# A change to a kernel

A Trainium2 kernel in raw Bass. Each change is traced through the code before it is run; then its result is given, and at the end why.

## The inputs

From the reference program:

~~~python
D_MODEL = 1024
BATCH = 1
SEQ = 256
DEPTH = 1
ATTN_HEADS = 6
ATTN_HEAD_DIM = 64
ATTN_WIDTH = ATTN_HEADS * ATTN_HEAD_DIM
MOBA_BLOCK = 256
MOBA_TOPK = 3
MOBA_QUERY_CHUNK = 64
SSD_HEADS = 6
SSD_HEAD_DIM = 64
SSD_WIDTH = SSD_HEADS * SSD_HEAD_DIM
SSD_GROUPS = 2
SSD_STATE = 128
SSD_CONV = 4
SSD_CHUNK = 128
XBC_WIDTH = SSD_WIDTH + 2 * SSD_GROUPS * SSD_STATE
POOL_WINDOWS = (2, 4, 8, 16)
POOL_GROUPS = len(POOL_WINDOWS)
POOL_GROUP_DIM = 64
POOL_WIDTH = POOL_GROUPS * POOL_GROUP_DIM
MIX_WIDTH = ATTN_WIDTH + SSD_WIDTH + POOL_WIDTH
IN_PROJ_WIDTH = 3 * ATTN_WIDTH + SSD_WIDTH + XBC_WIDTH + SSD_HEADS + POOL_WIDTH
FFN_HIDDEN = ((8 * D_MODEL // 3 + 255) // 256) * 256
NORM_EPS = 1e-6
NEG_INF = -1e30
CTX_LEN = 256
GRID_W = 64
N_HEADS = 8
HEAD_DIM = 64
D_ATTN = N_HEADS * 2 * HEAD_DIM
D_HYENA = D_MODEL
SHORT_CONV = 3
FILTER_EMB = 33
FILTER_ORDER = 64
DECAY_TARGET = 1e-2
FAST_DECAY_PCT = 0.3
SLOW_DECAY_PCT = 1.5
D_FF = 2816
ROPE_THETA = 10000.0
def setup_inputs(seed=0):
    out = dict(first_inputs(seed))
    for name, value in second_inputs(seed + 1).items():
        if name != "x":
            out[name + "_2"] = value
    return out
def setup_inputs(seed=0):
    import zlib
    import numpy as np
    out = dict(_drawn_inputs(seed))
    spreads = {}
    factors = {'conv_b': 3.688,
     'b_ada_2': 3.528,
     'norm_g_2': 4.758,
     'hy_conv_b_2': 8.0,
     'filt_b1_2': 6.502,
     'filt_b2_2': 5.885,
     'filt_b3_2': 4.794,
     'filt_freq_2': 8.0,
     'lambda_k1_2': 8.0,
     'subln_g_2': 8.0}
    for name, (base, spread) in spreads.items():
        noise = np.random.default_rng([zlib.crc32(name.encode()), seed]).standard_normal(out[name].shape)
        drawn = base * np.exp(spread * noise) if base else spread * noise
        out[name] = jnp.asarray(drawn.astype(out[name].dtype))
    for name, factor in factors.items():
        out[name] = (out[name] * factor).astype(out[name].dtype)
    return out
~~~

## The kernel

This version passes the check below. Parts that the changes do not touch are left out, as marked.

~~~python
from contextlib import ExitStack
import numpy as np
import concourse.bass as bass
from concourse import mybir
F32 = mybir.dt.float32
F32R = mybir.dt.float32r
ALU = mybir.AluOpType
ACT = mybir.ActivationFunctionType
AX = mybir.AxisListType
P = 128
D = 1024
KD = D // P
T = 256
FH = 2816
KH = FH // P
RAW = 5
HL = 3
BANKS = 4
# ... lines 19 to 21 left out
NT1 = 3
# ... lines 23 to 43 left out
def constants():
# ... lines 45 to 62 left out
    axis, half, i = p // 32 % 2, p // 16 % 2, p % 16
# ... lines 64 to 90 left out
    return dict(consts=c, rcount=rcount, rope=rope, dft=dft, filt_z=zt, decay=np.ascontiguousarray(decay))
# ... lines 92 to 96 left out
TURNED_IN = (2, 7)
TURNS = {
    "sq": dict(mix1=8, ffn1=4, pre2c=8, pre2x=8, post2=16, rows2=8, rows3=4),
# ... lines 100 to 109 stand in the diff
SQ1, PART1, ROOT1, INV1 = 96, 100, 102, 104
SQX, SQG, PARTX, ROOTX, INVX, TMPX = 106, 110, 114, 118, 122, 126
SQY, SQR, PARTY, ROOTY, INVY = 128, 136, 144, 152, 192
# ... lines 113 to 115 left out
PARTS2 = ((0, 0), (0, 1), (0, 2), (0, 3), (1, 0), (1, 1), (1, 2), (1, 3))
PAIRS2X, PAIRS2C = ((0, 1), (4, 1), (2, 4), (3, 4)), ((0, 1), (2, 1), (4, 1), (6, 1))
VALUES_IN = (5, 4, 5)
# ... lines 119 to 124 stand in the diff
SPECTRA_BANKS, BY_SCALAR = (5, 6, 1, 3, 5, 6, 1, 3), (4, 5)
SPECTRUM_AT = (10, 12, 14, 16)
GATE_AT = (0, 1, 4, 5, 2, 3, 6, 7)
# ... lines 128 to 130 left out
def since(kind, m):
    turns = list(TURNS[kind])
    return sum(TURNS[kind][t] for t in turns[:turns.index(m)])
class Slab:
    def __init__(self, name, j, src, at, kt, cols, k0, first, last, bank, oc):
        self.name, self.j, self.src, self.at, self.kt, self.cols = name, j, src, at, kt, cols
        self.k0, self.first, self.last, self.bank, self.oc = k0, first, last, bank, oc
# ... lines 138 to 154 left out
def plan():
    st = {"in1": stage_slabs("in1", N_IN1 - 1, banks=(0, 1))}
    for x in st["in1"]:
        x.j += 1
        x.bank = IN_BANKS[x.j]
# ... lines 160 to 162 left out
    st["up1"] = stage_slabs("up1", 2 * KH)
    st["down1"] = row_slabs_of("down1", KH)
    st["up2"] = stage_slabs("up2", 2 * KH, cols=2 * T)
    st["down2"] = half_slabs_of("down2", KH // 2)
    st["q2"] = stage_slabs("q2", banks=(0, 2))
    st["hy_x1"] = stage_slabs("hy_x1", banks=(1, 3))
    st["k2"] = stage_slabs("k2", cols=2 * T)
    st["v2"] = stage_slabs("v2", cols=2 * T)
    for name in WOVEN[:-1]:
        st[name] = stage_slabs(name, banks=(0, 1))
    for name in ("hy_out", "da_out"):
# ... lines 174 to 179 stand in the diff
        work += st[name]
    st["mixed"] = [x for pair in zip(st["q2"], st["hy_x1"]) for x in pair]
    work += st["mixed"]
    for name in ("k2", "v2") + WOVEN + ("da_out", "o2", "up3", "down3"):
        work += st[name]
    rides = {}
    for n in range(12):
        rides["up1", 3 * n + 5] = [n]
# ... lines 188 to 213 left out
def build(nc, d, out):
    st, work, ring = plan()
    with ExitStack() as ctx:
        def keep(name, shape, dt=F32):
            return ctx.enter_context(nc.sbuf_tensor(name, shape, dt))
        def place(at, name, shape, dt=F32):
            with ExitStack() as held:
                if at:
                    held.enter_context(nc.sbuf_tensor(f"below_{name}", [P, at // 4], F32))
                return held.enter_context(nc.sbuf_tensor(name, shape, dt))
        names = {}
        def sem(name):
            if name not in names:
                names[name] = ctx.enter_context(nc.semaphore(name))
            return names[name]
        KB = 1024
# ... lines 230 to 243 left out
        rinv = keep("rinv", [P, T])
        rtmp = keep("rtmp", [P, T])
        raw = keep("raw", [P, RAW, D])
        hi = keep("hi", [P, HL, D], F32R)
        lo = keep("lo", [P, HL, D], F32R)
        hsd = place(0, "hsd", [P, 2, 2 * D])
        spec_im = place(0, "spec_im", [P, KD, 2 * T])
        nl = keep("nl", [P, KD, 2 * T], F32R)
        proj = place(0, "proj", [P, KD, 2 * T])
        ygx = place(0, "ygx", [P, 2, D])
        nh = keep("nh", [P, KD, 2 * T], F32R)
        x_, c_ = slice(0, T), slice(T, 2 * T)
# ... lines 256 to 279 left out
        H = place(0, "H", [P, 2, KH, 2, T], F32R)
        sg = place(88 * KB, "sg", [P, 2, 2 * T])
# ... lines 282 to 314 left out
        pT2 = [place(at * KB, f"pT2_{n}", [P, 4, P]) for n, at in enumerate((90, 104))]
        dft = place(92 * KB, "dft_s", [P, 16, P])
        cvt = place(100 * KB, "cvt", [P, 4, T])
# ... lines 318 to 323 stand in the diff
        xgr = place(0, "xgr", [P, 2, D])
        squares = place(100 * KB, "squares", [P, 2, 512])
        diag = place(105 * KB, "diag", [P, 2, P])
# ... lines 327 to 340 left out
        ps = ctx.enter_context(nc.psum_tensor("ps", [P, 8, 512], F32))
# ... lines 342 to 349 left out
        hi_done, lo_done, slab_used = sem("hi_done"), sem("lo_done"), sem("slab_used")
        ada_used = sem("ada_used")
        bank_free = [sem(f"bank_free{b}") for b in range(BANKS)]
        block = ctx.enter_context(nc.Block())
# ... lines 354 to 364 stand in the diff
            return mod[:, 8 * q + k, s:s + 1]
        def gain_of(m, k):
            row = ["pre2x", "pre2c", "post2x", "post2c", "mod2x", "mod2c", "post_mix2", "pre3",
# ... lines 368 to 370 left out
        def _(sp):
            def load_x(half):
                w = slice(4 * half, 4 * half + 4)
# ... lines 374 to 390 left out
            for b, (tt, at, n) in enumerate(OUT_PARTS[:-1]):
                w = slice(at, at + n)
                sp.wait_ge(sem("x"), since("x", "rows3") + b + 1)
# ... lines 394 to 396 left out
        def _(pool):
# ... lines 398 to 400 left out
            def step(ins):
                nonlocal n
                n += 1
                ins.then_inc(sem("pool_step"), 1)
                pool.wait_ge(sem("pool_step"), n)
# ... lines 406 to 412 left out
            pool.wait_ge(slab_used, 2)
            pool.dma_start(cvec[:, :, :], d["cvec"]).then_inc(sem("c_landed"), 16)
            pool.wait_ge(sem("nh"), since("nh", "mix1") + KD)
            pool.wait_ge(sem("nl"), since("nl", "mix1") + KD)
# ... lines 417 to 444 left out
                    .then_inc(sem("xg_pool"), 1)
# ... lines 446 to 448 left out
            pool.wait_ge(sem("nl"), since("nl", "ffn1") + TURNS["nl"]["ffn1"])
# ... lines 450 to 486 left out
            pool.wait_ge(sem("hl_done"), 2 * KH)
# ... lines 488 to 498 left out
            pool.wait_ge(slab_used, st["down2"][-1].s + 1)
            pool.dma_start(rope[:, :, :], d["rope"]).then_inc(sem("rope_landed"), 16)
            pool.wait_ge(sem("gain_rows_landed"), 96)
            pool.wait_ge(slab_used, st["k2"][0].s + 1)
            pool.wait_ge(sem("kf_copied"), 6)
            pool.wait_ge(sem("kf_moved"), 2)
            pool.wait_ge(bank_free[3], st["down2"][-1].uses[3] + 1)
# ... lines 506 to 513 left out
            for x in st["hy_v"]:
                pool.wait_ge(bank_free[x.bank], x.use + 1)
                pool.tensor_tensor(u[:, x.j, :], u[:, x.j, :], cvt[:, x.j % 4, :], ALU.mult)\
                    .then_inc(sem("u_ready"), 1)
            for g in range(4):
# ... lines 519 to 526 left out
                if ft:
                    pool.wait_ge(sem("re_summed"), g + 1)
                    pool.wait_ge(sem("yf_ready"), g + 1)
                    for m, y in enumerate((proj, spec_im)):
# ... lines 531 to 533 left out
                        pool.tensor_tensor(high, low, high, ALU.subtract).then_inc(sem("folded"), 1)
            pool.wait_ge(sem("o2_ready"), 2 * HEADS2)
            pool.dma_start(gain_rows[:, :, :].rearrange("p n d -> p (n d)"),
                           gain_flat[3 * D:6 * D].unsqueeze(0).broadcast_to([P, 3 * D]))\
                .then_inc(sem("gain_rows_landed"), 16)
            pool.wait_ge(sem("gain_rows_landed"), 112)
            for b in range(2):
                w = slice(b * 512, b * 512 + 512)
# ... lines 542 to 547 stand in the diff
            def split(s):
                if s >= len(work):
                    return
                x = work[s]
                r, h, n = x.g % RAW, s % HL, x.kt * P
                act.wait_ge(raw_landed[r], 16 * (x.g // RAW) + 16)
                if s >= HL:
                    act.wait_ge(slab_used, s - HL + 1)
                act.activation(hi[:, h, 0:n], raw[:, r, 0:n], ACT.Copy).then_inc(hi_done, 1)
            def prime(n, func):
                act.activation(idle[:, n:n + 1], cc("one"), func)
            def got(x):
# ... lines 560 to 566 stand in the diff
                                   bias=0.0 if x.name == "up1" else small[:, SHIFT3 + q % 2:SHIFT3 + q % 2 + 1])\
                       .then_inc(sem("gate_open"), 1)
                elif x.j % 2 == 0:
                    if not q:
                        split(x.s + HL)
                    act.wait_ge(slab_used, x.s + 1)
                    if q >= 2:
                        act.wait_ge(sem("hl_done"), base + q - 1)
                    act.activation(sg[:, q % 2, 0:x.cols], got(x), ACT.Silu)\
                       .then_inc(bank_free[x.bank], 1)
                    if q:
                        split(x.s + HL)
                else:
                    split(x.s + HL)
                    act.wait_ge(bank_free[x.bank], x.use + 1)
                    act.activation(hidden(x, q, 0), gate_tile(x, q), ACT.Copy).then_inc(sem("hh_done"), 1)
            def feed(name):
# ... lines 584 to 589 stand in the diff
            def row_square(m, n, col, src, to=None):
                if n >= (2 if to is None else 1):
                    act.wait_ge(sem("sq"), since("sq", m) + n - (1 if to is None else 0))
                act.activation(squares[:, n % 2, :] if to is None else to, src, ACT.Square,
                               accum_out=small[:, col:col + 1]).then_inc(sem("sq"), 1)
            def row_root(m, n, parts, squared, col, part, to):
                act.wait_ge(sem("acc"), since("acc", m) + parts)
                act.wait_ge(sem("sq"), since("sq", m) + squared)
                act.activation(small[:, to:to + 1], small[:, col:col + 1], ACT.Sqrt,
                               scale=1.0 / D, bias=small[:, part:part + 1]).then_inc(sem("root"), 1)
            def bank_done(x, b, done):
                if b < 3:
                    act.wait_ge(sem("rows_done"), done + b + 1)
                else:
                    act.wait_ge(slab_used, x.s + 1)
            def pieces_rounded(m, between):
                if m == "pre3":
                    act.wait_ge(slab_used, st["o2"][-1].s + 1)
                    act.activation(nh[:, :, T:T + 2], mod[:, 6 * KD:7 * KD, 0:1].broadcast_to([P, KD, 2]), ACT.Copy)\
                       .then_inc(sem("nh"), 1)
# ... lines 610 to 613 left out
                       .then_inc(sem("nh"), 1)
# ... lines 615 to 618 left out
            def root(m, to=None, src=None, bias="eps"):
                act.wait_ge(sem("stat"), since("stat", m) + TURNS["stat"][m])
                act.activation(rtmp[:, :] if to is None else to, ps[:, STAT, 0:T] if src is None else src,
                               ACT.Sqrt, scale=1.0 / D, bias=cc(bias)).then_inc(sem("root"), 1)
# ... lines 623 to 625 left out
            for k in range(KD):
# ... lines 627 to 629 left out
                   .then_inc(sem("nh"), 1)
                if k == 3:
# ... lines 632 to 634 left out
                    act.activation(hi[:, 0, 0:512], raw[:, 0, 0:512], ACT.Copy).then_inc(sem("hi_half"), 1)
                    act.activation(hi[:, 0, 512:D], raw[:, 0, 512:D], ACT.Copy).then_inc(hi_done, 1)
# ... lines 637 to 643 left out
            def exps(t):
                for qt, (a, b) in enumerate(((0, 128), (128, 384))):
                    act.wait_ge(sem("nmax_ready"), 2 * t + qt + 1)
                    for h in range(2):
                        o = 4 * t + 2 * qt + h
                        act.activation(prob[:, t % 2, h, a:b], prob[:, t % 2, h, a:b], ACT.Exp,
                                       bias=small[:, 2 + o:3 + o], accum_out=small[:, 14 + o:15 + o])\
# ... lines 651 to 656 left out
            def turned(t):
                act.wait_ge(sem("pt_ready"), t + 1)
                act.activation(pT[:, t % 2, :, :], ps[:, 6:8, 0:384], ACT.Copy).then_inc(sem("pt_copied"), 1)
            def mixed_heads(t):
                act.wait_ge(sem("o1_ready"), t + 1)
                act.activation(nh[:, t, c_], ps[:, STAT, 0:T], ACT.Copy).then_inc(sem("o1_hi"), 1)
            for x in st["in1"]:
# ... lines 664 to 674 left out
                if p == 2:
# ... lines 676 to 682 left out
                    act.activation(dtA[0:6, 3, :], dtA[0:6, 3, :], ACT.Ln, bias=cc("one")[0:6, :])\
                       .then_inc(sem("dt_step"), 1)
                if 1 <= p <= 7:
                    j = p - 1
# ... lines 687 to 693 stand in the diff
                if p == 7:
                    act.wait_ge(sem("dte_arg"), 1)
                    act.activation(small[:, 64:70], small[:, 64:70], ACT.Exp).then_inc(sem("dte_ready"), 1)
# ... lines 697 to 701 left out
                if p == 9:
                    act.wait_ge(sem("conv1_done"), 7)
                    for w in (slice(0, NT1), slice(NT1, 7)):
                        act.activation(cT[:, w, :], cT[:, w, :], ACT.Silu).then_inc(sem("cT_ready"), 1)
# ... lines 706 to 710 left out
                if p == 11:
                    act.wait_ge(sem("ssd_made"), 2)
                    act.activation(btok[:, :, :], ps[:, STAT, 0:256].rearrange("p (g n) -> p g n", g=2),
                                   ACT.Copy).then_inc(sem("btok_copied"), 1)
                    act.wait_ge(sem("seg_ready"), 12)
                    act.activation(seg[:, :, :], seg[:, :, :], ACT.Exp).then_inc(sem("decay1_ready"), 1)
                if p == 13:
                    act.wait_ge(sem("ssd_made"), 4)
                    act.activation(prev[:, :], ps[:, 5, 0:384], ACT.Copy).then_inc(sem("prev_copied"), 1)
# ... lines 720 to 731 left out
                if p == 17:
                    act.wait_ge(sem("ystat_ready"), 1)
                    act.activation(yroot[:, :, :], streams(ps[:, 5, :]), ACT.Sqrt, scale=1.0 / 192,
                                   bias=cc("eps")).then_inc(sem("root_ready"), 1)
# ... lines 736 to 740 left out
                if p == 18:
                    for t in range(3):
                        act.wait_ge(sem("ymix_ready"), t + 1)
                        act.activation(nh[:, 3 + t, c_], yssd[:, t, :], ACT.Copy).then_inc(sem("ymix_hi"), 1)
# ... lines 745 to 810 left out
                    act.wait_ge(sem("xg_pool"), 2 + b + 1)
# ... lines 812 to 828 left out
            for k in range(KD):
                act.wait_ge(sem("piece_made"), since("piece_made", "pre2x") + k // 2 + 1)
                act.activation(nh[:, k, x_], ps[:, 4 + k // 2, k % 2 * T:k % 2 * T + T], ACT.Identity,
                               bias=shift_of("pre2x", k)).then_inc(sem("nh"), 1)
# ... lines 833 to 835 left out
                act.wait_ge(sem("rinv"), since("rinv", "pre2x") + 3 + b // 2)
# ... lines 837 to 852 left out
                act.wait_ge(sem("rinv"), since("rinv", "post2") + NORMS2.index((1, tt)) + 1)
# ... lines 854 to 856 left out
            def operand_pair(m, n, pairs, bank, cols):
                k0, gap = pairs[n]
                act.wait_ge(sem("piece_made"), since("piece_made", m) + n + 1)
                for j in range(2):
                    k = k0 + gap * j
                    act.activation(xv[:, k, :], ps[:, bank, j * T:j * T + T], ACT.Identity, scale=gain_of(m, k),
                                   bias=shift_of(m, k)).then_inc(sem("xg"), 1)
                act.wait_ge(sem("xg"), since("xg", m) + 2 * n + 2)
                act.activation(nh[:, k0:k0 + gap + 1:gap, cols], xv[:, k0:k0 + gap + 1:gap, :], ACT.Copy)\
                   .then_inc(sem("nh"), 1)
# ... lines 867 to 934 left out
                   .then_inc(sem("conv_mid"), 1)
# ... lines 936 to 987 left out
            for name in WOVEN:
                for x in st[name]:
# ... lines 990 to 1026 left out
                    if p == 34:
                        act.wait_ge(sem("oss_ready"), 2 * HEADS2)
                        act.activation(small[:, 208:224], small[:, 192:208], ACT.Sqrt, scale=1.0 / P,
                                       bias=cc("eps")).then_inc(sem("root_ready"), 1)
# ... lines 1031 to 1074 left out
            act.wait_ge(sem("x"), since("x", "rows3") + len(OUT_PARTS))
            act.dma_start(out[:, tt, at:at + n], xtok[:, tt, at:at + n]).then_inc(sem("out_landed"), 16)
        @block.vector
        def _(dve):
            n = 0
            def step(ins):
                nonlocal n
                n += 1
                ins.then_inc(sem("dve_step"), 1)
                return n
            def after(k):
                dve.wait_ge(sem("dve_step"), k)
# ... lines 1087 to 1099 left out
            def split(s):
                if s >= len(work):
                    return
                x = work[s]
                for m, g in x.chunks:
                    modulation(m, g)
                r, h, w = x.g % RAW, s % HL, x.kt * P
                dve.wait_ge(hi_done, s + 1)
                dve.tensor_tensor(lo[:, h, 0:w], raw[:, r, 0:w], hi[:, h, 0:w].bitcast(F32),
                                  ALU.subtract).then_inc(lo_done, 1)
            def got(x):
                return ps[:, x.bank, 0:x.cols]
            def up(x):
                q, base = x.j // 2, PAIRS[x.name]
# ... lines 1114 to 1120 stand in the diff
                        step(dve.tensor_copy(small[:, SHIFT3 + q % 2:SHIFT3 + q % 2 + 1], ps[:, x.bank, T:T + 1]))
                    dve.tensor_tensor(sg[:, q % 2, 0:T], ps[:, x.bank, x_], rinv[:, :], ALU.mult)\
                       .then_inc(bank_free[x.bank], 1)
                if x.name == "up3" and x.j % 2:
                    dve.wait_ge(slab_used, x.s + 1)
                    t, b = sg[:, q % 2, T:2 * T], small[:, SHIFT3 + 2 + q % 2:SHIFT3 + 3 + q % 2]
                    step(dve.tensor_copy(b, ps[:, x.bank, T:T + 1]))
                    k = step(dve.tensor_tensor(t, ps[:, x.bank, x_], rinv[:, :], ALU.mult))
                    after(k)
                    dve.wait_ge(sem("gate_open"), KH + q + 1)
                    dve.scalar_tensor_tensor(sg[:, q % 2, x_], t, b, sg[:, q % 2, x_], ALU.add, ALU.mult)\
                       .then_inc(bank_free[x.bank], 1)
                elif x.j % 2:
                    g = st[x.name][x.j - 1]
                    if x.name == "up1":
                        dve.wait_ge(sem("gate_open"), q + 1)
                    else:
                        dve.wait_ge(bank_free[g.bank], g.use + 1)
                    dve.wait_ge(slab_used, x.s + 1)
                    dve.tensor_tensor(sg[:, q % 2, 0:x.cols], sg[:, q % 2, 0:x.cols], got(x), ALU.mult)\
                       .then_inc(bank_free[x.bank], 1)
                if x.name == "up2" or x.j:
                    split(x.s + HL)
                if x.j % 2:
                    dve.wait_ge(sem("hh_done"), base + q + 1)
                    dve.tensor_tensor(hidden(x, q, 1), gate_tile(x, q), hidden(x, q, 0).bitcast(F32),
                                      ALU.subtract).then_inc(sem("hl_done"), 1)
            def reciprocal(m, to, src):
                dve.wait_ge(sem("root"), since("root", m) + 1)
                dve.reciprocal(to, src).then_inc(sem("rinv"), 1)
            def remainder(m, src, k, cols):
                dve.wait_ge(sem("nh"), since("nh", m) + k + 1)
                dve.scalar_tensor_tensor(nl[:, k, cols], src[:, k, :], shift_of(m, k), nh[:, k, cols].bitcast(F32),
                                         ALU.add, ALU.subtract).then_inc(sem("nl"), 1)
# ... lines 1155 to 1158 left out
            def row_inverse(m, n, col, to):
                dve.wait_ge(sem("root"), since("root", m) + n + 1)
                dve.reciprocal(small[:, to:to + 1], small[:, col:col + 1]).then_inc(sem("rinv"), 1)
            def piece(t, b):
                return t[:, b // 2, b % 2 * 512:b % 2 * 512 + 512]
            def bank_done(x, b, done):
                if b < 3:
                    dve.wait_ge(sem("rows_done"), done + b + 1)
                else:
                    dve.wait_ge(slab_used, x.s + 1)
            def taken(x, b, done):
                bank_done(x, b, done)
                dve.tensor_tensor(piece(xr, b), piece(xr, b), ps[:, b, :], ALU.add).then_inc(bank_free[b], 1)
# ... lines 1172 to 1180 left out
                dve.wait_ge(sem("rinv"), since("rinv", m) + n)
                dve.tensor_scalar(diag[:, tt, :], ident, small[:, col:col + 1], None, ALU.mult)\
                   .then_inc(sem("diag_ready"), 1)
            def piece_remainders(m):
                first = since("nh", m)
                if m == "pre3":
                    first += 1
                    dve.wait_ge(sem("nh"), first)
                    dve.tensor_tensor(nl[:, :, T:T + 2], mod[:, 6 * KD:7 * KD, 0:1].broadcast_to([P, KD, 2]),
                                      nh[:, :, T:T + 2].bitcast(F32), ALU.subtract).then_inc(sem("nl"), 1)
                for n, (bank, k0, kn, tt) in enumerate(PIECES):
                    tk = slice(tt * P, tt * P + P)
                    dve.wait_ge(sem("nh"), first + n + 1)
                    dve.tensor_tensor(nl[:, k0:k0 + kn, tk],
                                      ps[:, bank, 0:kn * P].rearrange("p (k n) -> p k n", k=kn),
                                      nh[:, k0:k0 + kn, tk].bitcast(F32), ALU.subtract).then_inc(sem("nl"), 1)
# ... lines 1197 to 1208 left out
            for k in range(KD):
                if k % 4 == 0:
                    dve.wait_ge(sem(f"x_landed{k // 4}"), 16)
                dve.wait_ge(sem("nh"), since("nh", "mix1") + k + 1)
                dve.scalar_tensor_tensor(nl[:, k, x_], xin[:, k, :], pc("norm_mix", k),
                                         nh[:, k, x_].bitcast(F32), ALU.mult, ALU.subtract)\
                   .then_inc(sem("nl"), 1)
                if k == 3:
                    for made, done, w in ((sem("hi_half"), sem("lo_half"), slice(0, 512)),
# ... lines 1218 to 1223 left out
            for m in range(1, 4):
                dve.wait_ge(sem("sq"), since("sq", "mix1") + 2 * m + 2)
# ... lines 1226 to 1230 left out
            dve.tensor_copy(dt_quarters[:, :], ps[:, 0, x_]).then_inc(sem("dt_by_vector"), 1)
            after(1)
# ... lines 1233 to 1236 left out
            def take_in(x):
                dve.wait_ge(slab_used, x.s + 1)
# ... lines 1239 to 1245 stand in the diff
                                                   pc("conv_w", 7 * (3 - lag) + j), cT[:, j, lag:T],
                                                   ALU.mult, ALU.add)
                    if lag < 3:
                        after(step(ins))
                ins.then_inc(sem("conv1_done"), 1)
            def masked(t):
                dve.wait_ge(sem("scores_ready"), t + 1)
                dve.scalar_tensor_tensor(prob[:, t % 2, :, :], ps[:, 2:4, 0:384], 0.125,
                                         cc("mask384", 384).unsqueeze(1).broadcast_to([P, 2, 384]),
# ... lines 1255 to 1278 left out
            def segments(j0, j1):
                for j in range(j0, j1):
                    ch, h = j // 6, j % 6
                    dve.scalar_tensor_tensor(seg[:, j, :], ps[:, (2, 3, 6)[j // 4], (j % 4) * P:(j % 4) * P + P],
                                             small[:, 40 + 6 * ch + h:41 + 6 * ch + h], cc("maskT", P),
                                             ALU.subtract, ALU.add).then_inc(sem("seg_ready"), 1)
# ... lines 1285 to 1303 left out
                    dve.wait_ge(sem("rinv"), since("rinv", "mix1") + 1)
# ... lines 1305 to 1459 left out
                    dve.wait_ge(sem("rinv"), since("rinv", "pre2c") + 1)
                if 10 <= x.j < 18:
                    k = x.j - 10
                    dve.scalar_tensor_tensor(xgc[:, k, :], ctxT[:, k, :], gain_of("pre2c", k), ric[:, :],
                                             ALU.mult, ALU.mult).then_inc(sem("xg"), 1)
# ... lines 1465 to 1482 left out
                dve.wait_ge(sem("rinv"), since("rinv", "pre2x") + b // 2 + 1)
                if b < 2:
                    dve.wait_ge(sem("xg_pool"), 2 + b + 1)
# ... lines 1486 to 1504 left out
                dve.wait_ge(sem("nh"), since("nh", "pre2x") + (k | 1) + 1)
                dve.scalar_tensor_tensor(nl[:, k, x_], ps[:, 4 + k // 2, k % 2 * T:k % 2 * T + T],
                                         shift_of("pre2x", k), nh[:, k, x_].bitcast(F32), ALU.add, ALU.subtract)\
                   .then_inc(sem("nl"), 1)
# ... lines 1509 to 1548 left out
                dve.wait_ge(sem("rinv"), since("rinv", "post2") + n + 1)
# ... lines 1550 to 1560 left out
                dve.wait_ge(sem("nh"), since("nh", m) + n + 1)
                dve.tensor_tensor(nl[:, k0:k0 + gap + 1:gap, cols], xv[:, k0:k0 + gap + 1:gap, :],
                                  nh[:, k0:k0 + gap + 1:gap, cols].bitcast(F32), ALU.subtract).then_inc(sem("nl"), 1)
# ... lines 1564 to 1608 left out
            for i in range(4):
                dve.wait_ge(sem("kf_ready"), (4, 4, 6, 8)[i])
                pair_remainder("mod2x", i, PAIRS2X, x_)
                if i == 1:
                    split(down2[-2].s + HL)
                if i == 2:
                    spectra(6)
# ... lines 1616 to 1622 stand in the diff
                dve.wait_ge(sem("conv_left"), k)
                dve.scalar_tensor_tensor(to[:, 0:T - 1], ps[:, x.bank, 1:T], pc("hy_w", 48 + j),
                                         to[:, 0:T - 1], ALU.mult, ALU.add).then_inc(bank_free[x.bank], 1)
            def rotated(x):
                base = 0 if x.name == "q2" else 8
                dve.wait_ge(slab_used, x.s + 1)
# ... lines 1629 to 1631 left out
                dve.stream_shuffle(part, ps[:, x.bank, x_], [(j + 16) % 32 for j in range(32)])\
                   .then_inc(sem("rot_part"), 1)
                dve.tensor_tensor(same, ps[:, x.bank, x_], rope[:, 0, :], ALU.mult)\
                   .then_inc(bank_free[x.bank], 1)
                dve.wait_ge(sem("rot_part"), base + x.j + 1)
                dve.tensor_tensor(part, part, rope[:, 1, :], ALU.mult).then_inc(sem("rot_sin"), 1)
                dve.wait_ge(sem("rot_sin"), base + x.j + 1)
                to = kT if x.name == "k2" else qT
                dve.wait_ge(bank_free[x.bank], x.use + 1)
                dve.tensor_tensor(to[:, x.j, x_], same, part, ALU.add).then_inc(sem("rot_done"), 1)
# ... lines 1642 to 1659 left out
            for x in st["v2"]:
                if x.j % 4 == 3:
                    o = 512 * (x.j // 4)
                    for tt in (2, 3):
                        if tt == 2:
                            dve.wait_ge(sem("v_done"), 3 * (x.j // 4) + 3)
                        else:
                            dve.wait_ge(slab_used, x.s + 1)
                        dve.tensor_copy(V[:, tt, o:o + 512], ps[:, tt, :]).then_inc(bank_free[tt], 1)
                split(x.s + HL)
            def mix_maps(r):
# ... lines 1671 to 1675 left out
                after(step(dve.reciprocal(small[:, inv:inv + 2], small[:, o:o + 2])))
                after(step(dve.tensor_scalar(small[:, 226:227], small[:, inv + 1:inv + 2], nlam,
# ... lines 1678 to 1680 left out
            def square_sum(r):
                dve.wait_ge(sem("otok_ready"), r + 1)
                if r >= 1:
                    dve.wait_ge(sem("oss_ready"), r)
                dve.tensor_tensor_reduce(out=rtmp[:, 0:P], in0=otok[:, r, :], in1=otok[:, r, :], scale=1.0,
# ... lines 1686 to 1692 stand in the diff
                                  ALU.mult).then_inc(sem("nmax2_ready"), 1)
            def spectrum(g):
                half, ft = g // 2, g % 2
                pair = "p (a n) -> p a n"
                w = slice(half * 512, half * 512 + 512)
                kr, ki = kre[:, ft, w].rearrange(pair, a=2), kim[:, ft, w].rearrange(pair, a=2)
                ur, ui = (ps[:, 2 + n, :].rearrange(pair, a=2) for n in range(2))
# ... lines 1700 to 1721 left out
            def epilogue(x):
# ... lines 1723 to 1726 left out
                elif x.name == "hy_out":
                    dve.wait_ge(slab_used, x.s + 1)
                    dve.wait_ge(sem("gates_ready"), 1)
                    dve.tensor_tensor(tT[:, x.j, :], gT[:, GATE_AT[x.j], :], got(x), ALU.mult)\
                       .then_inc(bank_free[x.bank], 1)
# ... lines 1732 to 1786 left out
            for x in st["da_out"]:
                dve.wait_ge(slab_used, x.s + 1)
                dve.tensor_tensor(tda[:, x.j % 4, :], gT[:, KD + GATE_AT[x.j], :], got(x), ALU.mult)\
                   .then_inc(bank_free[x.bank], 1)
                dve.wait_ge(bank_free[x.bank], x.use + 1)
                y = st["hy_out"][x.j]
                dve.wait_ge(bank_free[y.bank], y.use + 1)
# ... lines 1794 to 1799 left out
            def gained(m, b, row, squared):
                dve.wait_ge(sem("sq"), since("sq", m) + squared)
                dve.tensor_tensor(piece(yg, b), ps[:, b, :], gain_rows[:, row, b % 2 * 512:b % 2 * 512 + 512],
                                  ALU.mult).then_inc(bank_free[b], 1)
            def added_row(m, b, n, use):
                dve.wait_ge(sem("rinv"), since("rinv", m) + n % 4 + 1)
                dve.wait_ge(bank_free[b], use)
                dve.scalar_tensor_tensor(piece(xr, b), piece(yg, b), small[:, INV + n:INV + n + 1],
                                         piece(xr, b), ALU.mult, ALU.add).then_inc(sem("x"), 1)
            def next_gain(b):
                dve.wait_ge(sem("x"), since("x", "rows2") + b + 1)
# ... lines 1811 to 1827 left out
            added_row("rows2", 3, 1, free[3])
            next_gain(2)
            next_gain(3)
            piece_remainders("pre3")
            part("rows2", SUM + 4, 5, PART + 2)
            split(st["o2"][-2].s + HL)
            split(st["o2"][-1].s + HL)
            row_inverse("rows2", 2, ROOT + 2, INV + 2)
            diagonal("rows2", 3, 0, INV + 2)
            part("rows2", SUM + 6, 7, PART + 3)
            row_inverse("rows2", 3, ROOT + 3, INV + 3)
# ... lines 1839 to 1844 stand in the diff
            for tt in range(2):
                part("rows3", SUM + 8 + 2 * tt, 2 * tt + 1, PART + 4 + tt)
                for b in (2 * tt, 2 * tt + 1):
                    gained("rows3", b, 2, b + 1)
                row_inverse("rows3", tt, ROOT + 4 + tt, INV + 4 + tt)
                for b in (2 * tt, 2 * tt + 1)[:2 - tt]:
                    added_row("rows3", b, 4 + tt, free[b])
            for at in (512, 768):
                w = slice(at, at + 256)
                dve.wait_ge(bank_free[3], free[3])
# ... lines 1855 to 1857 left out
        def _(pe):
            mm = nc.tensor.matmul
            def begin(x):
                pe.wait_ge(lo_done, x.s + 1)
                if x.first and x.use:
                    pe.wait_ge(bank_free[x.bank], x.use)
            def products(x, k, x_hi, x_lo, first, last):
                h, wk, o = x.s % HL, slice(k * P, k * P + P), ps[:, x.bank, 0:x.cols]
# ... lines 1866 to 1870 left out
            def dense(x, cols=x_, ready=None, between=None, order=tuple(range(KD))):
                begin(x)
                for n, k in enumerate(order):
                    if between and n == KD - 1:
                        between()
                    if ready in TURNS["nl"]:
                        if n % 2 == 0:
                            pe.wait_ge(sem("nl"), since("nl", ready) + n // 2 + 1)
# ... lines 1879 to 1881 left out
                m.then_inc(slab_used, 1)
            def half_product(x, k, cols):
                h, wk, o = x.s % HL, slice(k * P, k * P + P), ps[:, x.bank, cols]
# ... lines 1885 to 1887 left out
            def dense_token_major(x):
                h, c = x.s % HL, x.j % 4
                pe.wait_ge(lo_done, x.s + 1)
                for tt in range(4):
                    if c == 0:
                        pe.wait_ge(bank_free[tt], x.uses[tt])
                    tk = slice(tt * P, tt * P + P)
                    for k in range(2):
                        wk, kk = slice(k * 512, k * 512 + 512), 2 * c + k
# ... lines 1897 to 1917 left out
            def row_slab(x, operand, ready=None, put=bank_products, free=None):
# ... lines 1919 to 1921 left out
                for b in range(4):
                    if free:
                        free(b)
                    elif x.first and x.uses[b]:
                        pe.wait_ge(bank_free[b], x.uses[b])
# ... lines 1927 to 1929 left out
                m.then_inc(slab_used, 1)
            def row_tail(slabs, operand, ready=None, put=bank_products, between=None):
                for b in range(4):
                    for x in slabs:
# ... lines 1934 to 1938 left out
                        if b == 3:
                            m.then_inc(slab_used, 1)
# ... lines 1941 to 1955 left out
            def hidden_ready(name):
                return lambda k: pe.wait_ge(sem("hl_done"), PAIRS[name] + k + 1)
            def turned_rows(m, gains, pooled, tail):
                for n, (bank, k0, kn, tt) in enumerate(PIECES):
                    if m == "pre3" and n < 2:
                        unread_products((6, 9)[n], 5, ident, ones)
                    if bank < 4:
                        pe.wait_ge(bank_free[bank], tail.uses[bank] + 1)
                    if tt:
                        pe.wait_ge(sem("xg"), gains + k0 // 4 + 1)
                    else:
                        pe.wait_ge(sem("xg_pool"), pooled + k0 // 4 + 1)
# ... lines 1968 to 1974 left out
                    o = mm(ps[:, 7, tt * P:tt * P + P], ones, diag[:, tt, :], start=True, stop=True)
                o.then_inc(sem("stat"), 1)
# ... lines 1977 to 1982 stand in the diff
                        o = products(x, k, nh[:, k, 0:x.cols], nl[:, k, 0:x.cols], k == 0, k == KD - 1)
                    o.then_inc(slab_used, 1)
                    yield x
            def gathered(m, acc, o):
                pe.wait_ge(sem("acc"), since("acc", m) + TURNS["acc"][m])
                return mm(o, ones, acc, start=True, stop=TURNS["acc"][m] == 7)
            SUM1 = ps[:, STAT, 0:T]
            def scores(t):
# ... lines 1991 to 1998 left out
                o.then_inc(sem("scores_ready"), 1)
# ... lines 2000 to 2039 left out
            def first_slab(x):
# ... lines 2041 to 2043 left out
                for half in range(2):
# ... lines 2045 to 2051 left out
                    for k in range(4 * half, 4 * half + 4):
                        wk = slice(k * P, k * P + P)
                        pe.wait_ge(sem("nl"), since("nl", "mix1") + k + 1)
# ... lines 2055 to 2211 left out
                    gathered("pre2c", ric[:, :], ps[:, 5, 0:T]).then_inc(sem("stat"), 1)
# ... lines 2213 to 2243 left out
            pe.wait_ge(sem("nl"), since("nl", "pre2c") + KD)
# ... lines 2245 to 2257 left out
                    pe.wait_ge(sem("nl"), since("nl", "pre2x") + k + 1)
# ... lines 2259 to 2311 left out
            def hidden_ready2(k):
                pe.wait_ge(sem("hl_done"), PAIRS["up2"] + k + 2)
# ... lines 2314 to 2317 left out
            def kernel_spectrum(n):
# ... lines 2319 to 2322 left out
                elif n >= 2:
                    pe.wait_ge(bank_free[b], st["down2"][-1].uses[b] + 1)
# ... lines 2325 to 2333 left out
            for i, x in enumerate(st["mixed"]):
# ... lines 2335 to 2342 left out
                if 6 <= i <= 9:
                    turn_pair("mod2c", i - 6, PAIRS2C, xc, 7 - i % 2, max(0, 2 * i - 14))
            for x in st["k2"]:
                dense(x, slice(0, 2 * T), "mod2c" if x.j == 0 else None)
# ... lines 2347 to 2349 left out
            def scores2(r):
                h, qt = r // 2, r % 2
                if r:
                    pe.wait_ge(sem("prob2_ready"), 2 * r)
                for m in range(2):
# ... lines 2355 to 2361 stand in the diff
                    pe.wait_ge(sem("pt2_copied"), r)
                for kt in range(4):
# ... lines 2364 to 2366 left out
            def values2(r):
# ... lines 2368 to 2371 left out
                else:
                    for tt in range(4):
                        pe.wait_ge(bank_free[tt], st["v2"][-1].uses[tt] + 1)
# ... lines 2375 to 2465 left out
def kernel(**inputs):
# ... lines 2467 to 2508 left out
    arrays = dict(
# ... lines 2510 to 2515 left out
        up2=pair_slabs(g["w_ff_in_2"][0, 0]), down2=(g["w_ff_out_2"][0, 0].reshape(KH // 2, 2, P, 2, 512)
                                                     .transpose(3, 0, 2, 1, 4).reshape(KH, P, D)),
        up3=pair_slabs(g["w_ff_in_2"][0, 1]), down3=g["w_ff_out_2"][0, 1].reshape(KH, P, D),
# ... lines 2519 to 2528 left out
~~~

## The check

Each version is built for the chip and then run in the instruction-level simulator with its race detector on. The run must end, and the outputs must be finite and agree with the reference within bounds. A version can fail by a data race, a semaphore race, a deadlock, NaN or inf, wrong values, a read of memory that it has not written, or a refusal by the build. The simulator fills memory that was never written with NaN and refuses most reads of bytes that still belong to an earlier tile.

## Change 1, to the kernel above

~~~diff
--- before.py
+++ after.py
@@ -100,10 +100,10 @@
     "acc": dict(ffn1=2, pre2c=7, pre2x=4, post2=8, rows2=4, rows3=2),
     "stat": dict(mix1=1, ffn1=1, pre2c=1, pre3=1),
     "root": dict(mix1=1, ffn1=2, pre2c=1, pre2x=4, post2=8, rows2=4, rows3=2),
-    "rinv": dict(mix1=1, ffn1=2, pre2c=1, pre2x=4, post2=8, rows2=4, rows3=2),
+    "rinv": dict(mix1=1, ffn1=3, pre2c=1, pre2x=4, post2=8, rows2=5, rows3=2),
     "xg": dict(ffn1=2, pre2c=8, pre2x=6, mod2x=8, mod2c=8, rows2=2),
-    "nh": dict(mix1=8, ffn1=6, pre2c=8, pre2x=8, mod2x=4, mod2c=4, pre3=7),
-    "nl": dict(mix1=8, ffn1=6, pre2c=8, pre2x=8, mod2x=4, mod2c=4, pre3=7),
+    "nh": dict(mix1=8, ffn1=6, pre2c=8, pre2x=8, mod2x=4, mod2c=4, pre3=7, norm3=8),
+    "nl": dict(mix1=8, ffn1=6, pre2c=8, pre2x=8, mod2x=4, mod2c=4, pre3=7, norm3=8),
     "piece_made": dict(ffn1=6, pre2x=4, mod2x=4, mod2c=4, pre3=6),
     "x": dict(final1=4, post2=8, rows2=4, rows3=5),
 }
@@ -119,6 +119,7 @@
 OUT_ORDER = (6, 7, 3, 4, 5, 0, 1, 2)
 SUM, ROOT, PART, INV = 96, 108, 114, 120
 SHIFT3 = 126
+NORMED3 = 14
 OUT_PARTS = ((0, 0, 512), (0, 512, 512), (1, 0, 512), (1, 512, 256), (1, 768, 256))
 PIECES = ((4, 0, 4, 0), (6, 0, 2, 1), (7, 2, 2, 1), (5, 4, 4, 0), (3, 4, 2, 1), (2, 6, 2, 1))
 PIECES_OF_PAIR = (2, 3, 5, 6)
@@ -174,6 +175,8 @@
         st[name] = stage_slabs(name)
     st["o2"] = row_slabs_of("o2", KD)
     st["up3"] = stage_slabs("up3", 2 * KH, cols=T + 2)
+    for x in st["up3"][NORMED3:]:
+        x.cols = 2 * T
     st["down3"] = row_slabs_of("down3", KH)
     work = []
     for name in ("in1", "out1", "up1", "down1", "up2", "down2"):
@@ -318,6 +321,8 @@
         yt = place(100 * KB, "yt", [P, 4, T])
         tT = place(50 * KB, "tT", [P, KD, T])
         tda = place(58 * KB, "tda", [P, 4, T])
+        xn3 = place(44 * KB, "xn3", [P, KD, T])
+        parts3 = place(52 * KB, "parts3", [P, 2, KD, T], F32R)
         xtok = xr
         gain_rows = place(70 * KB, "gain_rows", [P, 3, D])
         yg = place(92 * KB, "yg", [P, 2, D])
@@ -354,11 +359,15 @@
         PAIRS = {"up1": 0, "up2": KH, "up3": 2 * KH}
         STREAMS = ("x", "c")
         def hidden(x, q, half):
-            return H[:, 0, q, half, :] if x.cols <= T + 2 else H[:, :, q, half, :]
+            return H[:, :, q, half, :] if x.name == "up2" else H[:, 0, q, half, :]
         def streams(ap):
             return ap.rearrange("p (s n) -> p s n", s=2)
         def gate_tile(x, q):
-            return sg[:, q % 2, 0:T] if x.cols <= T + 2 else streams(sg[:, q % 2, :])
+            return streams(sg[:, q % 2, :]) if x.name == "up2" else sg[:, q % 2, 0:T]
+        def normed3(x):
+            return x.name == "up3" and x.j >= NORMED3
+        def left_of(x):
+            return sg[:, x.j // 2 % 2, x.j % 2 * T:x.j % 2 * T + T]
         def shift_of(m, k):
             q = {"pre2": 0, "mod2": 3, "pre3": 6}[m[:4]]
             s = 1 if m[-1] == "c" else 0
@@ -542,6 +551,13 @@
                 pool.wait_ge(sem("x"), since("x", "rows2") + b + 1)
                 pool.tensor_tensor(xgr[:, 0, w], xr[:, 0, w], gain_rows[:, 1, w], ALU.mult)\
                     .then_inc(sem("xg_pool"), 1)
+            pool.wait_ge(sem("nl"), since("nl", "pre3") + TURNS["nl"]["pre3"])
+            pool.wait_ge(sem("rinv"), since("rinv", "rows2") + TURNS["rinv"]["rows2"])
+            for n in range(4):
+                w = slice(2 * n, 2 * n + 2)
+                step(pool.tensor_tensor(xn3[:, w, :], nh[:, w, x_].bitcast(F32), nl[:, w, x_].bitcast(F32), ALU.add))
+                pool.tensor_tensor(xn3[:, w, :], xn3[:, w, :], rinv[:, :].unsqueeze(1).broadcast_to([P, 2, T]),
+                                   ALU.mult).then_inc(sem("xg_pool"), 1)
         @block.scalar
         def _(act):
             act.dma_start(first[:, :], d["params"][:, 0:FIRST]).then_inc(sem("par_landed"), 16)
@@ -560,7 +576,18 @@
                 return ps[:, x.bank, 0:x.cols]
             def up(x):
                 q, base = x.j // 2, PAIRS[x.name]
-                if x.name != "up2" and x.j % 2 == 0:
+                if normed3(x):
+                    if x.j % 2 == 0:
+                        act.wait_ge(sem("hl_done"), base + q - 1)
+                    act.wait_ge(slab_used, x.s + 1)
+                    act.activation(left_of(x), ps[:, x.bank, 0:T], ACT.Copy).then_inc(sem("left_taken"), 1)
+                    split(x.s + HL)
+                    act.wait_ge(bank_free[x.bank], x.use + 1)
+                    if x.j % 2 == 0:
+                        act.activation(sg[:, q % 2, 0:T], sg[:, q % 2, 0:T], ACT.Silu).then_inc(sem("gate_open"), 1)
+                    else:
+                        act.activation(hidden(x, q, 0), gate_tile(x, q), ACT.Copy).then_inc(sem("hh_done"), 1)
+                elif x.name != "up2" and x.j % 2 == 0:
                     split(x.s + HL)
                     act.wait_ge(bank_free[x.bank], x.use + 1)
                     act.activation(sg[:, q % 2, 0:T], sg[:, q % 2, 0:T], ACT.Silu,
@@ -584,6 +611,11 @@
                 prime(1, ACT.Silu)
                 for x in st[name]:
                     up(x)
+                    if name == "up3" and 4 <= x.j < 4 + KD:
+                        k = x.j - 4
+                        act.wait_ge(sem("xg_pool"), 6 + k // 2 + 1)
+                        act.activation(parts3[:, 0, k, :], xn3[:, k, :], ACT.Identity, bias=shift_of("pre3", k))\
+                           .then_inc(sem("nh"), 1)
             def rounded(m, src, k, cols):
                 act.wait_ge(sem("xg"), since("xg", m) + k + 1)
                 act.activation(nh[:, k, cols], src[:, k, :], ACT.Identity, bias=shift_of(m, k)).then_inc(sem("nh"), 1)
@@ -687,7 +719,7 @@
                     act.wait_ge(sem("u1_done"), p + 1)
                     act.activation(cT[:, j, :], u1[:, XBC1 + j, :], ACT.Identity,
                                    scale=pc("conv_w", 21 + j), bias=pc("conv_b", j))\
-                       .then_inc(sem("conv1_tap"), 1)
+                       .then_inc(sem("conv_mid"), 1)
                 if p == 6:
                     act.wait_ge(sem("lam_dots"), 1)
                     act.activation(small[:, 82:84], small[:, 82:84], ACT.Exp).then_inc(sem("lam_exp"), 1)
@@ -1114,7 +1146,26 @@
                 if x.name != "up2" and x.j == 0:
                     split(x.s + HL)
                     dve.wait_ge(sem("stat"), since("stat", {"up1": "ffn1", "up3": "pre3"}[x.name]) + 1)
-                    after(step(dve.tensor_copy(rinv[:, :], ps[:, 7, 0:T])))
+                    dve.tensor_copy(rinv[:, :], ps[:, 7, 0:T]).then_inc(sem("rinv"), 1)
+                    m = {"up1": "ffn1", "up3": "rows2"}[x.name]
+                    dve.wait_ge(sem("rinv"), since("rinv", m) + TURNS["rinv"][m])
+                if normed3(x):
+                    dve.wait_ge(sem("left_taken"), x.j - NORMED3 + 1)
+                    o = dve.tensor_tensor(left_of(x), ps[:, x.bank, T:2 * T], left_of(x), ALU.add)
+                    if x.j % 2 == 0:
+                        o.then_inc(bank_free[x.bank], 1)
+                    else:
+                        k = step(o)
+                        dve.wait_ge(sem("gate_open"), KH + q + 1)
+                        after(k)
+                        dve.tensor_tensor(sg[:, q % 2, 0:T], sg[:, q % 2, 0:T], left_of(x), ALU.mult)\
+                           .then_inc(bank_free[x.bank], 1)
+                    split(x.s + HL)
+                    if x.j % 2:
+                        dve.wait_ge(sem("hh_done"), base + q + 1)
+                        dve.tensor_tensor(hidden(x, q, 1), gate_tile(x, q), hidden(x, q, 0).bitcast(F32),
+                                          ALU.subtract).then_inc(sem("hl_done"), 1)
+                    return
                 if x.name != "up2" and x.j % 2 == 0:
                     dve.wait_ge(slab_used, x.s + 1)
                     if x.name == "up3":
@@ -1239,7 +1290,7 @@
                 dve.tensor_tensor(u1[:, x.j, :], got(x), rinv[:, :], ALU.mult).then_inc(sem("u1_done"), 1)
             def conv_taps(j):
                 src = u1[:, XBC1 + j, :]
-                dve.wait_ge(sem("conv1_tap"), j + 1)
+                dve.wait_ge(sem("conv_mid"), j + 1)
                 dve.wait_ge(sem("u1_done"), XBC1 + j + 1)
                 for lag in (1, 2, 3):
                     ins = dve.scalar_tensor_tensor(cT[:, j, lag:T], src[:, 0:T - lag],
@@ -1616,7 +1667,7 @@
                     split(down2[-1].s + HL)
             spectra(7)
             def outer_taps(x, to, k):
-                dve.wait_ge(sem("conv_mid"), k)
+                dve.wait_ge(sem("conv_mid"), 7 + k)
                 j = x.at
                 dve.scalar_tensor_tensor(to[:, 1:T], ps[:, x.bank, 0:T - 1], pc("hy_w", j), to[:, 1:T],
                                          ALU.mult, ALU.add).then_inc(sem("conv_left"), 1)
@@ -1686,7 +1737,7 @@
                                          scalar=0.0, op0=ALU.mult, op1=ALU.add,
                                          accum_out=small[:, 192 + r:193 + r]).then_inc(sem("oss_ready"), 1)
             def largest(r):
-                dve.wait_ge(sem("s2_ready"), r + 1)
+                dve.wait_ge(sem("scores_ready"), NT1 + r + 1)
                 o = 228 + 2 * (r % 2)
                 after(step(dve.tensor_reduce(small[:, o:o + 2], ps[:, 4:6, :], AX.X, ALU.max)))
                 dve.tensor_scalar(small[:, 96 + 2 * r:98 + 2 * r], small[:, o:o + 2], -0.125, None,
@@ -1839,6 +1890,12 @@
             diagonal("rows2", 4, 1, INV + 3)
             for x in st["up3"]:
                 up(x)
+                if 5 <= x.j < 5 + KD:
+                    k = x.j - 5
+                    dve.wait_ge(sem("nh"), since("nh", "norm3") + k + 1)
+                    dve.scalar_tensor_tensor(parts3[:, 1, k, :], xn3[:, k, :], shift_of("pre3", k),
+                                             parts3[:, 0, k, :].bitcast(F32), ALU.add, ALU.subtract)\
+                       .then_inc(sem("nl"), 1)
             for x in st["down3"]:
                 split(x.s + HL)
             free = [n + 1 for n in st["down3"][0].uses]
@@ -1977,6 +2034,18 @@
             def fed(st_up, m):
                 for x in st_up:
                     begin(x)
+                    if normed3(x):
+                        if x.j == NORMED3:
+                            pe.wait_ge(sem("nl"), since("nl", "norm3") + KD)
+                        h = x.s % HL
+                        for k in range(KD):
+                            wk = slice(k * P, k * P + P)
+                            mm(streams(ps[:, x.bank, :]), hi[:, h, wk], parts3[:, :, k, :], start=k == 0, stop=False)
+                            o = mm(ps[:, x.bank, 0:T], lo[:, h, wk], parts3[:, 0, k, :], start=False,
+                                   stop=k == KD - 1)
+                        o.then_inc(slab_used, 1)
+                        yield x
+                        continue
                     for k in range(KD):
                         if x.j == 0 and k % 2 == 0:
                             pe.wait_ge(sem("nl"), since("nl", m) + PIECES_OF_PAIR[k // 2] + (m == "pre3"))
@@ -2355,7 +2424,7 @@
                     a = 64 * m
                     o = mm(ps[:, 4 + m, :], qT[a:a + 64, h, qt * P:qt * P + P],
                            kT[a:a + 64, h, :], start=True, stop=True)
-                o.then_inc(sem("s2_ready"), 1)
+                o.then_inc(sem("scores_ready"), 1)
             def turn2(r):
                 pe.wait_ge(sem("pmix_ready"), r + 1)
                 if r:
~~~

### Trace

1. The hunks, in order.
- TURNS: `rinv` ffn1 goes 2→3 and rows2 4→5; `nh` and `nl` gain norm3=8 as a last key.
- `NORMED3 = 14`; up3 slabs from j=14 get cols 512.
- New SBUF names `xn3` (44 KB) and `parts3` (52 KB).
- `hidden` and `gate_tile` now select by name; `normed3` and `left_of` are added.
- Pool: four add/multiply pairs on `xn3`, with `step`, `xg_pool`, `nl` and `rinv`.
- Scalar: a new branch in `up` using `left_taken`, `gate_open` and `hh_done`; `feed` rounds `parts3[:, 0]`.
- `conv1_tap` becomes `conv_mid`; `s2_ready` becomes `scores_ready`.
- Vector: the copy to `rinv` increments `rinv`; a new branch in `up`; remainders go to `parts3[:, 1]`.
- PE: a new product loop in `fed`.

2. Space. `H[:, 0]` is 22·2·256·4 = 45056 bytes, exactly 44 KB, and up3 uses only that half. `xn3` is 8·256·4 = 8192 bytes, 44–52 KB. `parts3` is 16384 bytes, 52–68 KB. `gain_rows` starts at 70 KB and `sg` at 88 KB. `tT` (50–58 KB) and `tda` (58–62 KB) belong to hy_out and da_out, before o2. The placement of `xr` is in left-out lines, so its overlap cannot be checked. Every printed name is clear.

3. `rinv` counts. Does each new turn have an increment? up1 j=0 adds the third ffn1 increment. In rows2 the four `row_inverse` increments are followed by the copy at up3 j=0, the fifth. Vector waits `since + TURNS` right after the copy, so its own read of `rinv` is covered. For rows3, `since("rinv", m) + n % 4 + 1` shifts by the same amount. The counts agree.

4. Merged semaphores. `conv_mid` first gets j=0..6, seven increments, and XBC_WIDTH/128 = 896/128 = 7. `outer_taps` waits for 7+k. `scores_ready` gets NT1=3 from `scores(t)`, then one per r; `largest` waits for 3+r+1. Both phases of each semaphore have one producing engine in the printed lines. Nothing printed lets a foreign increment meet these waits.

5. `xg_pool`. The pre2x waits `2 + b + 1` with b<2 use values 3 and 4. The rows2 increments give 5 and 6. The new pieces are 7..10, and scalar waits for `6 + k // 2 + 1`: 7 at k=0, 8 at k=3, 10 at k=7. These match.

6. Pool inputs. `nl` pre3 complete (7) means vector has read all seven `nh` pre3 writes, and the fifth rows2 `rinv` means the broadcast copy has landed. So `nh`, `nl` and `rinv` are ready. The values are right too: (nh+nl)·rinv is the normalised row, and `shift_of("pre3", k)` adds the shift afterwards. All operands are in SBUF, which GpSimd can access.

7. Pool's `step`. Each trip adds into `xn3[:, w, :]`, then reads the same bytes in the multiply. What orders the two? Only the wait inside `step`:
`nonlocal n` / `n += 1` / `ins.then_inc(sem("pool_step"), 1)` / `pool.wait_ge(sem("pool_step"), n)`.
The added loop is `for n in range(4):`, placed directly in the pool function that encloses `step`. Assigning `n` there makes it that function's variable, and `nonlocal n` binds to exactly this one. The loop therefore overwrites the step counter.

8. By hand, with S earlier pool steps:
- Trip 0: n=0, w=0:2; `step` sets n=1. The add brings `pool_step` to S+1, but the wait asks for 1.
- Trip 1: the loop resets n=1; `step` makes it 2, while S+2 is needed.
- Trip 3: n=3; `step` makes it 4, while S+4 is needed.
The slices are right, since `w` is computed before `step`. The wait is right only if S=0. The earlier calls of `step` are in left-out lines, but no printed use outside the new loop accounts for the helper existing, so S≥1 is nearly sure. For any S≥1, trip 0's wait is already met by an earlier step, before the add completes.

9. Does queue order close this? The Trainium skill says of GPSIMD that consecutive Pool instructions are not a barrier between cores, and that a semaphore wait is needed where one core reads what another wrote. Here the partitions are the same in add and multiply, so on silicon each core reads its own bytes in its own order. The Trainium skill does not say how the simulator's detector treats that case. This kernel waits on completion after a dependent pool step, the discipline of raw code with completion-based ordering, and here the wait covers nothing. The multiply reads and overwrites `xn3` with the add's completion unobserved: a read-after-write and a write-after-write.

10. Scalar and vector in `up`, first normed slab j=14 (q=7). Scalar waits for `hl_done` ≥ base+6, so the q=5 readers of `sg[:, 1]` are done. It waits for `slab_used`, copies 0:T, and increments `left_taken` to 1. Vector waits for 1, adds columns T:2T, and increments `bank_free`. The two engines touch the bank in turn. Scalar waits for `bank_free`, applies Silu, and brings `gate_open` to KH+8. At j=15 vector waits for `left_taken` 2, adds, waits for KH+8 and its own step, multiplies and frees the bank. Each slab frees its bank once. The last, j=43, needs `left_taken` 30, and 44−14 = 30.

11. Deadlock question. Scalar does `split` before its `bank_free` wait, and vector frees the bank before its own `split` needs `hi_done`. Scalar's `xg_pool` wait at j=4 needs vector only through j=0. Vector's `nh` wait at j=5+k needs scalar's j=4+k. PE at j=14 needs the eighth `nl`, issued at vector j=12. No cycle appears.

12. PE. The moving operand `parts3[:, :, k, :]` is 2×256 = 512 columns, one bank. The first matmul starts the whole 512; the low-weight product adds to 0:T. The halves hold hi·xh+lo·xh and hi·xl, and vector sums them. Columns T:2T never get `stop=True`, but `last_mm` has no observable effect on hardware by the Trainium skill. The values come out right.

13. Weighing. Counts, banks and arithmetic hold in the printed lines. The one fault found is the clobbered `n`, which leaves the in-place multiply on `xn3` unordered with the add before it in trip 0 for any S≥1, and in later trips too when S is larger. The race detector is expected to report it. What remains uncertain is whether it orders Pool with itself, and the hidden earlier steps.

Verdict before the run: it fails with a data race (chance of passing: 22 in 100).

### Result

The version failed with a data race.

~~~text
RaceCondition: Single-core race (core 0)
READ(xn3) without proper synchronization with prior op WRITE(xn3) which is Pool instruction #100, but this READ is only synchronized with Pool instructions through #99.
Prior Instruction I-1043 :  PL TensorTensor wait:S[rinv]>=22 out=[dt.float32@xn3_set:[[2048, 128], [1, 512]]] in=[dt.float32@nh_set:[[4096, 128], [512, 2], [1, 256]], dt.float32@nl_set:[[4096, 128], [512, 2], [1, 256]]] op=AluOpType.add  update:S[pool_step]++1
Current Instruction I-1045 :  PL TensorTensor wait:S[pool_step]>=1 out=[dt.float32@xn3_set:[[2048, 128], [1, 512]]] in=[dt.float32@xn3_set:[[2048, 128], [1, 512]], dt.float32@rinv_set:[[256, 128], [0, 2], [1, 256]]] op=AluOpType.mult  update:S[xg_pool]++1
~~~

## Trying a fix

Step 7 found it: the added `for n in range(4):` overwrites the counter of `step`. Operation #100 is I-1043, the add that writes `xn3`; I-1045, the multiply, waits only for `pool_step` >= 1, which is trip 0's value in step 8, met by an earlier step. Another loop name cures it.

~~~diff
--- before.py
+++ after.py
@@ -554,6 +554,6 @@
             pool.wait_ge(sem("nl"), since("nl", "pre3") + TURNS["nl"]["pre3"])
             pool.wait_ge(sem("rinv"), since("rinv", "rows2") + TURNS["rinv"]["rows2"])
-            for n in range(4):
-                w = slice(2 * n, 2 * n + 2)
+            for b in range(4):
+                w = slice(2 * b, 2 * b + 2)
                 step(pool.tensor_tensor(xn3[:, w, :], nh[:, w, x_].bitcast(F32), nl[:, w, x_].bitcast(F32), ALU.add))
                 pool.tensor_tensor(xn3[:, w, :], xn3[:, w, :], rinv[:, :].unsqueeze(1).broadcast_to([P, 2, T]),
~~~

With `b` as the loop name, `n` keeps the number of earlier Pool steps, so each multiply waits for the count that its own add brings. The slices stay the same and `b` is not read afterwards in the printed lines. A second fault may still show: the reuse of the bytes of `xn3` and `parts3`, or the merged `conv_mid` and `scores_ready`, whose increments cross phases partly in left-out lines. Chance of passing: 66 in 100.

The patched version passed the check.

The run agrees that, with the counter left alone, each multiply waits for its own add; that `n` counted every earlier Pool step rests on left-out lines. The rename cures the fault, adds no wait, and gives up no part of the change; no other printed Pool loop uses `n`. The forecast's second fault did not appear. The merged semaphores and the placements passed only together with the rest, so no such hunk is proven alone, and the patched version was not run on a chip.

## Why change 1 failed

The deciding rule comes from the race detector's message: a Pool read after a Pool write needs a wait or an explicit drain that covers that write; queue order alone does not count. Before the change, the printed lines changed `n` only inside `step`, so its waits counted every earlier step.

On a chip, add and multiply start at the same partition, so each Q7 core reads only what it wrote itself. The Trainium skill's page "GPSIMD Engine Reference" warns of stale reads across different cores. Whether this pair would do harm there is open; not run.

The trace in hindsight. The forecast was right, and by the right cause; steps 7 and 8 decided it and hold. One clause of step 13 is too narrow: it ties the later trips to the case "when S is larger". Trip t waits for t+1, and `pool_step` can already stand at S+t before that trip's add completes, so for any S≥1 all four trips are uncovered. Step 8 rested on left-out lines for "S≥1 is nearly sure"; the race settles that earlier steps existed. Step 9's doubt, whether the detector orders Pool with itself, is settled as well: it does not without a covering wait or an explicit drain. Step 2 could not check the placement of `xr`; the patched version leaves every placement alone, and its pass shows no harm from it in the simulator. The same pass agrees with the conclusions of steps 3 to 6 and 10 to 12 there, without testing each alone.

To carry over. When code is added to a function whose helper counts semaphore steps through `nonlocal`, check that no name it assigns, a loop variable included, reuses the counter's name, and compute the first emitted wait value by hand.
